# A change to a kernel

A Trainium2 kernel in raw Bass. Each change is traced through the code before it is run; then its result is given, and at the end why.

## The inputs

From the reference program:

~~~python
D_MODEL = 1024
BATCH = 1
SEQ = 512
DEPTH = 1
DA_HEADS = 8
DA_DH = 64
DA_QK = DA_HEADS * 2 * DA_DH
DA_V = DA_HEADS * 2 * DA_DH
DA_QBLOCK = 128
ROPE_THETA = 10000.0
GDN_HEADS = 8
GDN_DK = 128
GDN_DV = 128
GDN_QK = GDN_HEADS * GDN_DK
GDN_VW = GDN_HEADS * GDN_DV
GDN_CONV_DIM = 2 * GDN_QK + GDN_VW
CONV_K = 5
GDN_CHUNK = 64
N_EXPERTS = 16
EXPERT_FF = 2048
CAP_FACTOR = 2
NORM_EPS = 1e-6
IN_WIDTH = 2 * DA_QK + DA_V + GDN_CONV_DIM + GDN_VW + 4 * GDN_HEADS + 2 * D_MODEL
CHUNK = 64
BAND_PREV = 8
BAND = (BAND_PREV + 1) * CHUNK
REL_CLIP = 256
N_REL = REL_CLIP + CHUNK
W_A = D_MODEL // 2
HEAD_A = 64
H_A = W_A // HEAD_A
W_B = D_MODEL // 2
HEAD_B = 64
H_B = W_B // HEAD_B
DECAY_LORA = 64
A_LORA = 64
GATE_LORA = 128
D_FF = 4 * D_MODEL
ATT_COLS = 3 * W_A
RWKV_COLS = 3 * W_B + DECAY_LORA + A_LORA + GATE_LORA
GATE_COLS = 2 * D_MODEL
IN_COLS = ATT_COLS + RWKV_COLS + GATE_COLS
RMS_EPS = 1e-6
GN_EPS = HEAD_B * 1e-5
NEG_INF = -1e30
def setup_inputs(seed=0):
    out = dict(first_inputs(seed))
    for name, value in second_inputs(seed + 1).items():
        if name != "x":
            out[name + "_2"] = value
    return out
def setup_inputs(seed=0):
    import zlib
    import numpy as np
    out = dict(_drawn_inputs(seed))
    spreads = {}
    factors = {'gdn_norm_w': 3.597,
     'lambda_q1': 3.628,
     'lambda_k1': 8.0,
     'subln_w': 2.994,
     'norm2_w': 2.814,
     'lambda_k2': 2.856}
    for name, (base, spread) in spreads.items():
        noise = np.random.default_rng([zlib.crc32(name.encode()), seed]).standard_normal(out[name].shape)
        drawn = base * np.exp(spread * noise) if base else spread * noise
        out[name] = __import__('jax').numpy.asarray(drawn.astype(out[name].dtype))
    for name, factor in factors.items():
        out[name] = (out[name] * factor).astype(out[name].dtype)
    return out
~~~

## The kernel

This version passes the check below. Parts that the changes do not touch are left out, as marked.

~~~python
import math
from contextlib import ExitStack
import numpy as np
import concourse.bass as bass
from concourse import mybir
F32 = mybir.dt.float32
F32R = mybir.dt.float32r
ALU = mybir.AluOpType
ACT = mybir.ActivationFunctionType
AX = mybir.AxisListType
P = 128
T = 512
TC = T // P
D = 1024
DC = D // P
# ... lines 16 to 20 left out
FF = 2048
# ... lines 22 to 94 left out
CHAINS = (
# ... lines 96 to 101 left out
    "w_loaded0 256, w2_loaded0 352",
    "w_loaded1 256, w2_loaded1 352",
    "w_loaded2 256, w2_loaded2 336",
# ... lines 105 to 112 stand in the diff
    "n1_tp 8, n2_tp 8, n3_tp 8, n4_tp 8",
    "qk_proj 16, iv_c32_0 16, ro_logits 1, iv_c32_3 8, up_proj 32",
    "qk_rot 16, ab_turned 1, ro_turned 2, dn_proj 23",
# ... lines 116 to 124 left out
    "gn_turned 16, iv_mm2 12",
# ... lines 126 to 161 left out
    "gd_eg 4, t_rn 4",
    "gd_decay 16, t_exps 12",
# ... lines 164 to 173 stand in the diff
    "lam_sum 1, b_rc 16, dn_part 8",
    "n1_dg 4, wab_low 1, n2_second 4, n3_dg 4, n4_dg 4",
# ... lines 176 to 218 left out
    "sc_second0 4, g_bonus 4, g_yb 2, m2_lo 8",
# ... lines 220 to 227 left out
CHAIN_OF = {}
# ... lines 229 to 239 left out
M_HT = M_X + TC * D
M_RING = M_HT + DC * T
SLOT = DC * 256
SLOTS = 3
M_HI = M_RING + 2 * SLOT
M_DYN = M_HI + 2 * SLOT
# ... lines 246 to 248 left out
def build_program(nc, a):
    ctx = ExitStack()
    with ctx:
        sbuf_at = (nc.sbuf_base + 127) // 128 * 128
        S = nc.alloc_sbuf_tensor_at("S", [P, M_END], F32, offset=sbuf_at)
        PS = ctx.enter_context(nc.psum_tensor("PS", [P, 8, 512], F32))
        sems = {}
        def sem(name):
            first = CHAIN_OF.get(name, (name, 0))[0]
            if first not in sems:
                sems[first] = ctx.enter_context(nc.semaphore(first))
            return sems[first]
        def count(name, value):
            return sem(name), value + CHAIN_OF.get(name, (name, 0))[1]
        def at(off, *shape):
            n = 1
            for s in shape:
                n *= s
            v = S[:, off:off + n]
            if len(shape) == 2:
                v = v.rearrange("p (a b) -> p a b", a=shape[0])
            elif len(shape) == 3:
                v = v.rearrange("p (a b c) -> p a b c", a=shape[0], b=shape[1])
            return v
# ... lines 273 to 300 left out
        WH = [at(M_HI + s * SLOT, DC, 256) for s in range(2)]
# ... lines 302 to 341 left out
        def load(name, src, done, value):
            where[name] = len(loads)
            loads.append((src, done, value))
        for j in range(8):
            load(("qk", j), cols(a["w_in"], C_Q + 256 * j), "qk_proj", 2 * (j + 1))
# ... lines 347 to 354 left out
        for k in range(4):
            for n, (m, w, c) in enumerate(((2, a["w_in"], C_GATE_A), (3, a["w_in"], C_GATE_G),
# ... lines 357 to 360 left out
        def slot_of(name):
            n = where[name]
            third = M_DYN + (12288 if n < where[("m", 0, 2)] else 26624)
            return at(third if n % SLOTS == 2 else M_RING + (n % SLOTS) * SLOT, *((4, T) if name[0] in ("v", "o") else (DC, 256)))
        def await_slot(eng, name):
            n = where[name]
            eng.wait_ge(*count(f"w_loaded{n % SLOTS}", 16 * (n // SLOTS + 1)))
        splits = list(where)
        turn_of = {n: k for k, n in enumerate(splits)}
        r_blocks = {}
        def r32(v):
            g, o = divmod(v.offset - M_HT, SLOT)
            if g not in r_blocks:
                r_blocks[g] = nc.alloc_sbuf_tensor_at(f"r_block{g}", [P, SLOT], F32R, offset=sbuf_at + 4 * (M_HT + g * SLOT))
            return bass.AP(r_blocks[g][:, 0:1].tensor, o, [[SLOT, P]] + [list(d) for d in v.ap[1:]])
        def rounded(v):
            return r32(v).bitcast(F32)
# ... lines 378 to 382 left out
        def half_at(o, s):
            return at(o + s * SLOT, SLOT)
        def split_act(act, name):
# ... lines 386 to 389 left out
            if k >= 2:
                _, done, value = loads[where[splits[k - 2]]]
                act.wait_ge(*count(done, value))
            act.activation(r32(WH[k % 2]), slot_of(name), ACT.Copy).then_inc(sem("w_high"), 1)
        def split_pool(pool, name):
# ... lines 395 to 397 left out
            pool.wait_ge(*count("w_high", k + 1))
            w = slot_of(name)
            pool.tensor_tensor(r32(w), w, rounded(WH[k % 2]), ALU.subtract).then_inc(sem("w_low"), 1)
        def await_split(pe, name):
            pe.wait_ge(*count("w_low", turn_of[name] + 1))
        def parts_of(name):
            high = at(M_HI + turn_of[name] % 2 * SLOT, 4, T) if name[0] in ("v", "o") else WH[turn_of[name] % 2]
            return high, slot_of(name)
        def norm_bank(tag, dc):
            return dc
        def norm_act(act, tag, ready, weight, first=None):
# ... lines 409 to 421 left out
            if first:
                first()
            norm_out_act(act, tag, weight)
        SQ1 = at(M_DYN + 20480 + 2048, TC, D)
        def first_features_act(act):
            act.activation(warm, eps, ACT.Ln).then_inc(sem("n1_ln"), 1)
            split_act(act, ("qk", 0))
            act.wait_ge(*count("vec_in", 16))
            norm_out_act(act, "n1", "norm1")
            split_act(act, ("qk", 1))
# ... lines 432 to 467 left out
        def norm_low_dve(dve, tag, low, weight):
            for dc in range(DC):
                dve.wait_ge(*count(tag + "_ht", dc + 1))
                dve.scalar_tensor_tensor(r32(low[:, dc, :]), PS[:, dc, :], vec(weight, dc), rounded(HT[:, dc, :]),
                                         ALU.mult, ALU.subtract).then_inc(sem(tag + "_lo"), 1)
# ... lines 473 to 482 left out
        def keep_busy(pe, bank, n, width=256):
            for _ in range(n):
                pe.matmul(PS[:, bank, 0:width], ident, const("mask4")[:, 0:width], start=True, stop=True)
        def keep_warm(pe, bank, n):
            for _ in range(n):
                pe.matmul(PS[:, bank, 256:512], ident, const("mask4")[:, 0:256], start=True, stop=True)
        def feature_tile(pe, out, w, off, src):
            for dc in range(DC):
                mm = pe.matmul(out, w[:, dc, off:off + P], src[:, dc, :], start=(dc == 0), stop=(dc == DC - 1))
            return mm
        def split_tile(pe, out, w, off, low, arrive=None):
            high_w, low_w = w
            for dc in range(DC):
                if arrive:
                    pe.wait_ge(*count(arrive, dc + 1))
                wh, wl = (r32(v[:, dc, off:off + P]) for v in (high_w, low_w))
                pe.matmul(out, wh, r32(HT[:, dc, :]), start=(dc == 0), stop=False)
                pe.matmul(out, wh, r32(low[:, dc, :]), start=False, stop=False)
                mm = pe.matmul(out, wl, r32(HT[:, dc, :]), start=False, stop=(dc == DC - 1))
            return mm
        def split_tile_from(pe, out, w, off, high, low):
            high_w, low_w = w
            for dc in range(DC):
                wh, wl = (r32(v[:, dc, off:off + P]) for v in (high_w, low_w))
                pe.matmul(out, wh, r32(high[dc]), start=(dc == 0), stop=False)
                pe.matmul(out, wh, r32(low[:, dc, :]), start=False, stop=False)
                mm = pe.matmul(out, wl, r32(high[dc]), start=False, stop=(dc == DC - 1))
            return mm
        def split_tile_high(pe, out, w, off):
            for dc in range(DC):
                wh, wl = (r32(v[:, dc, off:off + P]) for v in w)
                pe.matmul(out, wh, r32(HT[:, dc, :]), start=(dc == 0), stop=False)
                pe.matmul(out, wl, r32(HT[:, dc, :]), start=False, stop=False)
        def split_tile_low(pe, out, w, off, low):
            for dc in range(DC):
                mm = pe.matmul(out, r32(w[0][:, dc, off:off + P]), r32(low[:, dc, :]), start=False, stop=(dc == DC - 1))
            return mm
        def wide_token_tile(pe, out, w, high, low, kh, tc):
            high_w, low_w = w
            s = slice(tc * P, (tc + 1) * P)
            for dc in range(4):
                hi = r32(high[:, 4 * kh + dc, s])
                pe.matmul(out, hi, r32(high_w[:, dc, :]), start=(kh == 0 and dc == 0), stop=False)
                pe.matmul(out, hi, r32(low_w[:, dc, :]), start=False, stop=False)
                mm = pe.matmul(out, r32(low[:, 4 * kh + dc, s]), r32(high_w[:, dc, :]), start=False, stop=(kh == 1 and dc == 3))
# ... lines 528 to 555 left out
        def attention_pe(pe):
            for p in range(16):
                if p % 2 == 0:
                    await_split(pe, ("qk", p // 2))
                if p >= 4:
                    pe.wait_ge(*count("qk_rot", p - 3))
                split_tile(pe, PS[:, p % 4, :], parts_of(("qk", p // 2)), P * (p % 2), HTL, "n1_lo" if p == 0 else None)\
# ... lines 563 to 751 left out
        def attention_dve(dve):
# ... lines 753 to 768 left out
            dve.tensor_tensor(r32(WABL), wab, rounded(WABH), ALU.subtract).then_inc(sem("wab_low"), 1)
            dve.wait_ge(*count("lam_exp", 1))
            dve.tensor_tensor(nlam, lam_e[:, 1:2], lam_e[:, 0:1], ALU.subtract).then_inc(sem("lam_diff"), 1)
# ... lines 772 to 1024 left out
        def inv_step_dve(dve, w, n, i):
# ... lines 1026 to 1036 left out
            dve.tensor_tensor(w["W"][:, :, s], w["W"][:, :, s], tmp, ALU.subtract).then_inc(sem(f"iv_step{l}"), 1)
# ... lines 1038 to 1060 left out
        def inv_x5_dve(dve, w, n):
            l, b = w["l"], w["bank"]
            for i, (src, dst) in enumerate(pairs_of(w)):
# ... lines 1064 to 1067 left out
                if i == 0:
                    s = slice(0, 32) if w["forward"] else slice(32, 64)
                    dve.wait_ge(*count(f"iv_asm{l}", 10 * n + 6))
                    dve.transpose(w["X64"][dst, :, s], blocks(w["XT"])[src, :, dst]).then_inc(sem(f"iv_asm{l}"), 1)
# ... lines 1072 to 1117 left out
        def turn_back_pe(pe, gr, places):
            for i in places:
                pe.wait_ge(*count("gn_scaled", 8 * gr + i + 1))
                if i == 0:
                    pe.wait_ge(*count("an_ot", AH))
                    pe.wait_ge(*count("zn_ln", (HG + 1) * gr))
# ... lines 1124 to 1473 left out
        def head_norms_act(act, gr):
            for d in range(2):
                act.wait_ge(*count(f"sc_second{d}", 2 * (gr + 1)))
            act.activation(warm, eps, ACT.Ln).then_inc(sem("zn_ln"), 1)
# ... lines 1478 to 1480 left out
            for hl in range(HG):
                act.wait_ge(*count("zn_sum", HG * gr + hl + 1))
                act.activation(ZN[gr][:, hl, :], PS[:, 2 + hl, :], ACT.Ln, bias=eps, scale=1.0 / P).then_inc(sem("zn_ln"), 1)
            for hl in range(HG):
                act.wait_ge(*count("zn_ln", (HG + 1) * gr + 1 + hl + 1))
                act.activation(ZN[gr][:, hl, :], ZN[gr][:, hl, :], ACT.Exp, scale=-0.5).then_inc(sem("zn_r"), 1)
        def head_norms_dve(dve, gr):
            for hl in range(HG):
                h = HG * gr + hl
                dve.wait_ge(*count("zn_r", h + 1))
# ... lines 1491 to 1547 left out
        def attention_low_pool(pool, s):
            pool.wait_ge(*count("ot_high", s + 1))
            o = half_at(M_DYN, s)
            pool.tensor_tensor(r32(o), o, rounded(half_at(M_DYN + 14336 - 2048 * s, 0)), ALU.subtract).then_inc(sem("ot_low"), 1)
# ... lines 1552 to 1636 left out
        def merge_act(act):
            for k in range(4):
                for m in (2, 3, 0, 1):
# ... lines 1640 to 1645 left out
                    for j in range(2):
                        g = MG_T[:, 2 * (m - 2) + j, :]
                        act.wait_ge(*count("mg_scaled", 4 * k + 2 * (m - 2) + j + 1))
                        act.activation(g, g, ACT.Tanh, scale=0.5)\
                            .then_inc(sem("mg_tanh"), 1)
            for j in range(1, 4):
                split_act(act, ("o", j))
            def first(tc):
# ... lines 1654 to 1667 left out
        def merge_dve(dve):
            for k in range(4):
# ... lines 1670 to 1675 left out
                for m in range(2):
                    for j in range(2):
                        dve.wait_ge(*count("mg_tanh", 4 * k + 2 * m + j + 1))
# ... lines 1679 to 1684 left out
                for j in range(2):
# ... lines 1686 to 1691 left out
                    dve.tensor_tensor(r32(MTL[n]), MG_N[:, j, :], rounded(MT[:, n, :]), ALU.subtract).then_inc(sem("mg_lo"), 1)
# ... lines 1693 to 1838 left out
        def moe_landed(i, k):
            _, done, value = place(0 if is_first(i) else 1, k)
            return count(done, value if is_first(i) else i * 64 + value)
        def moe_load(eng, i, k):
            kind, e, q = chunk_kind(k)
            o, done = moe_at(isinstance(i, int), k)
            if kind == "down":
                src, dst = wd_v[i, e, :, q, :, :], at(o, 4, D)
            else:
                src, dst = (wg_v if kind == "gate" else wu_v)[i, e, :, q, :, :], at(o, 2, FF)
            if not isinstance(i, int):
                src = src.rearrange("a p x n -> (a p) x n")
            eng.dma_start(dst, src).then_inc(sem(done), 16)
        def moe_loads(eng):
            for k in range(24):
                if k < FIRST:
                    for name, value in FREE[k]:
                        eng.wait_ge(*count(name, value))
# ... lines 1857 to 1884 left out
        def router_dve(dve):
# ... lines 1886 to 1891 left out
            dve.tensor_tensor(LOG, LOG, spread(rmax, NE), ALU.subtract).then_inc(sem("ro_shift"), 1)
# ... lines 1893 to 1930 left out
        def experts_pe(pe):
# ... lines 1932 to 2014 left out
            def body(i):
# ... lines 2016 to 2022 left out
                for b, sel in enumerate((SELW, SELW2)):
# ... lines 2024 to 2080 left out
        def experts_dve(dve):
# ... lines 2082 to 2085 left out
            def select(i, pos, done):
                if is_first(i):
                    pair = POS
                else:
                    dve.tensor_copy(flat2(POS2), pos).then_inc(sem("mo_pair"), 1)
                    dve.wait_ge(*count("mo_pair", done + 1))
# ... lines 2092 to 2150 left out
        def weighted_rows_pool(pool, tc):
            pool.wait_ge(*count("mo_acc", 8 * (PAIRS - 1) + 2 * (tc + 1)))
            if tc == 0:
                pool.wait_ge(*count("router_in", 32))
            if tc == 2:
                pool.wait_ge(*count("mo_acc", 8 * PAIRS))
            pool.tensor_tensor(XW[tc], X[:, tc, :], NORMF, ALU.mult).then_inc(sem("n3_w"), 1)
        def final1_act(act):
# ... lines 2159 to 2168 left out
            split2_act(act, ("qk", 0))
# ... lines 2170 to 2174 left out
            split2_act(act, ("qk", 1))
# ... lines 2176 to 2198 left out
        def spread_rates_pe(pe, tag, low):
            pe.wait_ge(*count(tag + "_dg", TC))
            pe.wait_ge(*count(low, DC))
# ... lines 2202 to 2208 left out
        B2 = M_DYN
        loads2 = []
        where2 = {}
        def load2(name, src, dst_shape, done, value):
            where2[name] = len(loads2)
            loads2.append((src, dst_shape, done, value))
# ... lines 2215 to 2218 left out
        for j in range(4):
            load2(("qk", j), cols2(a["w_in_2"], 256 * j), full, "b_qk", 2 * (j + 1))
# ... lines 2221 to 2226 left out
        MERGE2 = ((0, 0), (0, 1), (1, 0), (1, 3), (1, 1), (2, 2), (2, 0), (2, 3), (2, 1), (3, 2), (3, 0), (3, 3), (3, 1))
        def merged2(k, m):
            return 2 * MERGE2.index((k, m)) + 2
        for j, (k, m) in enumerate(EARLY_GATES2):
# ... lines 2231 to 2234 left out
        for k, m in MERGE2:
# ... lines 2236 to 2243 left out
                load2(("d", j), a["w_down_2"][0, 256 * j:256 * (j + 1), :].rearrange("(f p) n -> p f n", p=P), rows2,
                      "dn_proj", j + 1)
        def slot2(name):
            n = where2[name]
            third = B2 + 16384 if n < where2[("r", 0)] else M_X if n < where2[("m", 0, 0)] else B2 + 22528
            return at(third if n % SLOTS == 2 else M_RING + (n % SLOTS) * SLOT, *loads2[n][1])
        LOW3 = at(B2 + 24576, DC, T)
# ... lines 2251 to 2283 stand in the diff
            eng.wait_ge(*count(f"w2_loaded{n % SLOTS}", 16 * (n // SLOTS + 1)))
        x2_dram = nc.dram_tensor("x_between", (P, TC * D), F32, kind="Internal").ap()
# ... lines 2286 to 2302 left out
        rc2 = at(B2 + 19536, 32)
        EG2_OUT = [at(B2 + o + T * j, T) for o in (19968, 22016, 18432) for j in range(2)]
# ... lines 2305 to 2310 stand in the diff
            for p in range(8):
                dve.wait_ge(*count("b_qk", p + 1))
# ... lines 2313 to 2318 left out
        def band_pe(pe):
            for p in range(8):
                if p % 2 == 0:
                    await_split2(pe, ("qk", p // 2))
                if p >= 4:
                    pe.wait_ge(*count("b_qk_done", p - 3))
                split_tile(pe, PS[:, p % 4, :], parts2(("qk", p // 2)), P * (p % 2), LOW3, "n3_lo" if p == 0 else None).then_inc(sem("b_qk"), 1)
# ... lines 2326 to 2328 left out
            for kh in range(2):
                await_split2(pe, ("v", kh))
                for tc in range(TC):
                    wide_token_tile(pe, PS[:, 4 + tc, :], parts2(("v", kh)), HT, LOW3, kh, tc).then_inc(sem("b_v"), 1)
# ... lines 2333 to 2363 left out
            def early_gates(s):
                j, third = divmod(s - 1, 3)
# ... lines 2366 to 2368 left out
                high_w, low_w = parts2(name)
                if third == 0:
                    await_split2(pe, name)
                    if j:
                        pe.wait_ge(*count("eg2_done", j))
                for r in range(8 * third, 8 * third + 8):
# ... lines 2375 to 2378 left out
                if third == 2:
                    mm.then_inc(sem("eg2_proj"), 1)
            for s in range(UNITS2 + 4):
# ... lines 2382 to 2386 left out
                if s == UNITS2 + 3:
                    await_split2(pe, ("r", 0))
                    pe.wait_ge(*count("b_biased", UNITS2))
                    split_tile(pe, PS[:, 0, :], parts2(("r", 0)), 0, LOW3).then_inc(sem("r_proj"), 1)
                if s >= 4:
                    values(s - 4)
        def band_act(act):
            for p in range(8):
                if p % 2 == 0 and p:
                    split2_act(act, after2(("qk", p // 2)))
            for j in range(2):
                split2_act(act, after2(("v", j)))
# ... lines 2399 to 2401 left out
            split2_act(act, ("e", 1))
# ... lines 2403 to 2414 left out
            def output(m):
                act.wait_ge(*count("b_pv", TC * (m + 1)))
                act.activation(YAT[:, m, :], PS[:, 6, :], ACT.Copy).then_inc(sem("b_yat"), 1)
            act.wait_ge(*count("x2_kept", 16))
            for s in range(UNITS2 + 4):
                if s >= 8 and s % TC == 0:
                    output(s // TC - 2)
                if s >= 4 and s % 3 == 1:
# ... lines 2423 to 2425 left out
                    if j == 1:
                        split2_act(act, ("e", 2))
                    if j == 3:
                        split2_act(act, ("r", 0))
# ... lines 2430 to 2434 left out
        def band_dve(dve):
# ... lines 2436 to 2445 left out
            for u, (m, tc) in enumerate(BAND):
# ... lines 2447 to 2477 left out
        cmid, cend, e_mid, e_end, e_rest = (small(4, TC) for _ in range(5))
# ... lines 2479 to 2487 left out
        def turn_pe(pe, n, src):
            if n >= 2:
                pe.wait_ge(*count("t_tok", n - 1 if n < 4 else n))
            for tc in range(TC):
                mm = pe.transpose(PS[:, turned_bank(n), block_of(tc)], src[:, block_of(tc)], ident)
# ... lines 2493 to 2509 left out
        def shift_pe(pe):
# ... lines 2511 to 2519 left out
            for i in range(1, 14):
                if i % 2 == 0:
                    await_split2(pe, ("r", i // 2))
                if i >= 4:
                    pe.wait_ge(*count("r_shift", i - 3))
                split_tile(pe, PS[:, i % 4, :], parts2(("r", i // 2)), P * (i % 2), LOW3).then_inc(sem("r_proj"), 1)
# ... lines 2526 to 2544 left out
        def shift_act(act):
            def gates(m):
                for w, (dst, bias) in enumerate(((LW, s_w0h), (AG, s_a0h))):
# ... lines 2548 to 2560 left out
            for i in range(14):
                t = R_ORDER[i]
                if i % 2 == 0 and i < 12:
                    split2_act(act, ("r", i // 2 + 1))
# ... lines 2565 to 2601 left out
        def shift_dve(dve):
            def decays(m):
# ... lines 2604 to 2616 left out
                dve.tensor_tensor(Cg, Cg, spread(cmid[:, m, :], P), ALU.subtract).then_inc(sem("t_cs"), 1)
                dve.tensor_tensor(e_rest[:, m, :], cend[:, m, :], cmid[:, m, :], ALU.subtract).then_inc(sem("t_ends"), 1)
                dve.wait_ge(*count("t_cs", 2 * m + 1))
                dve.tensor_tensor(LW[:, m, :], C, LW[:, m, :], ALU.subtract).then_inc(sem("t_cs"), 1)
# ... lines 2621 to 2679 left out
        SCO = at(M_HI, 4, H2, T)
# ... lines 2681 to 2686 left out
        LNR = at(M_HI + 2048, 2, WA)
        BNS = at(M_HI, TC, WA)
        SQS = at(M_HI + 3072, H2, 64)
# ... lines 2690 to 2699 left out
        LATE = half_lane(2, slice(HG, 2 * HG), at(B2 + 21504, HG, T), B2 + 14336, B2 + 19456, B2 + 27648, M_RING, 0)
        EARLY = half_lane(3, slice(0, HG), SELECT2, B2 + 14848, B2 + 20480, B2 + 27904, M_RING + 2048, 4)
# ... lines 2702 to 2843 left out
        def state_pe(pe):
            heads = [(h, h // 2, h % 2) for h in range(H2)]
            def values(c, bank, part, first, last):
                for h, m, d in heads:
                    mm = pe.matmul(PS[:, bank + d, 64 * m:64 * m + 64], SCO[:, part, h, block_of(c)],
                                   VT[:, c, 64 * h:64 * h + 64], start=(first and h < 2), stop=(last and h >= 6))
                return mm
            def states(c, bank, part, first):
                for h, m, d in heads:
                    s = slice(64 * d, 64 * d + 64)
                    mm = pe.matmul(PS[:, bank + d, 64 * m:64 * m + 64], AR[m][s, c, part, :],
                                   HS_[s, m, :], start=(first and h < 2), stop=(not first and h >= 6))
# ... lines 2856 to 2864 left out
            for c in range(TC):
# ... lines 2866 to 2883 left out
                pe.wait_ge(*count("s_sa_copied", c + 1))
# ... lines 2885 to 2889 left out
                for h, m, d in heads:
                    mm = pe.matmul(PS[:, 2 + d, 64 * m:64 * m + 64], SCO[:, 1, h, block_of(c)],
# ... lines 2892 to 2897 stand in the diff
                act.wait_ge(*count("s_sa", c + 1))
# ... lines 2899 to 2904 stand in the diff
            def bonus_values(half):
                h = slice(4 * half, 4 * half + 4)
# ... lines 2907 to 2915 left out
            def spreads(c):
# ... lines 2917 to 2921 left out
                dve.scalar_tensor_tensor(y, spread(gm[:, g], 64), -1.0 / 64, y, ALU.mult, ALU.add).then_inc(sem("g_cent"), 1)
                dve.wait_ge(*count("g_cent", c + 1))
# ... lines 2924 to 2929 stand in the diff
                    if c:
                        dve.wait_ge(*count("s_faded", c))
# ... lines 2932 to 2945 left out
                spreads(c)
                if c < 2:
# ... lines 2948 to 2953 stand in the diff
            mm.then_inc(sem("g_gate"), 1)
        def rout_pe(pe):
# ... lines 2956 to 2959 left out
            keep_warm(pe, 2, 6)
            for m in range(4):
# ... lines 2962 to 2968 stand in the diff
        def rout_act(act):
            act.activation(warm, eps, ACT.Ln).then_inc(sem("g_ln"), 1)
            act.wait_ge(*count("g_var", TC))
# ... lines 2972 to 2980 stand in the diff
            dve.wait_ge(*count("g_gate", 2))
            dve.wait_ge(*count("g_cent", TC))
            rstd = grid(gv, TC)
            for half in range(2):
# ... lines 2985 to 2990 left out
                dve.tensor_tensor(y, y, every(LNR[:, 0, c], TC), ALU.mult).then_inc(sem("g_step"), 1)
                dve.wait_ge(*count("g_step", n + half + 2))
# ... lines 2993 to 2998 stand in the diff
        def out2_tile(pe, out, w, kh, tc):
            s = slice(tc * P, (tc + 1) * P)
            for dc in range(4):
                hi = r32(MT[:, 4 * kh + dc, s])
                pe.matmul(out, hi, r32(w[0][:, dc, :]), start=(kh == 0 and dc == 0), stop=False)
                pe.matmul(out, hi, r32(w[1][:, dc, :]), start=False, stop=False)
# ... lines 3005 to 3023 stand in the diff
                    pe.wait_ge(*count("m2_done", 4 * (k - 1) + 2 * (m + 1)))
                if k and m >= 2:
                    pe.wait_ge(*count("m2_scaled", 4 * (k - 1) + 2 * (m - 1)))
                for j in range(2):
# ... lines 3028 to 3030 left out
                    else:
                        mm = split_tile(pe, out, parts2(("m", k, m)), P * j, LOW3G)
                    mm.then_inc(sem("m2_proj"), 1)
            pe.wait_ge(*count("m2_lo", DC // 2))
            for j in range(4):
                half, kh = divmod(j, 2)
                await_split2(pe, ("o", j))
                if j == 1:
                    pe.wait_ge(*count("m2_lo", DC))
                for tc in range(TC):
                    if j == 0:
                        pe.wait_ge(*count("m2_done", 13 + tc))
# ... lines 3043 to 3053 stand in the diff
                        act.activation(gate, gate, ACT.Tanh, scale=0.5, bias=s_gbh[:, g:g + 1]).then_inc(sem("m2_tanh"), 1)
            for j in range(1, 4):
                split2_act(act, ("o", j))
# ... lines 3057 to 3068 left out
        def merge2_dve(dve):
            for k in range(4):
                for m in range(2):
# ... lines 3072 to 3081 left out
                    for j in range(2):
# ... lines 3083 to 3085 left out
                        if m and k:
                            dve.wait_ge(*count("m2_lo", 2 * k - 1 + j))
                        dve.scalar_tensor_tensor(dst, MG_T[:, 2 * m + j, :], 1.0, PS[:, 2 * m + j, :], ALU.add, ALU.mult)\
                            .then_inc(sem("m2_done"), 1)
                for j in range(2):
# ... lines 3091 to 3096 left out
                    dve.tensor_tensor(r32(MTL2[n]), MG_N2[:, j, :], rounded(MT[:, n, :]), ALU.subtract).then_inc(sem("m2_lo"), 1)
# ... lines 3098 to 3103 left out
        def rows_of(U, tc):
            return U[tc] if isinstance(U, list) else U[:, tc, :]
# ... lines 3106 to 3120 left out
        FT = D_FF // P
        FH = FT // 2
# ... lines 3123 to 3128 left out
        def ffn_pe(pe):
# ... lines 3130 to 3138 left out
            for hf in range(2):
                for t in range(FH * hf, FH * hf + FH):
                    if t % 2 == 0:
                        await_split2(pe, ("u", t // 2))
# ... lines 3143 to 3146 left out
                    split_tile(pe, PS[:, t % 4, :], parts2(("u", t // 2)), P * (t % 2), LOW4, None if t else "n4_lo")\
# ... lines 3148 to 3153 left out
                for f in range(FH * hf, FH * hf + FH - 2 * hf):
                    if f % 2 == 0:
                        await_split2(pe, ("d", f // 2))
                    pe.wait_ge(*count("up_lo", f + 1))
                    wh, wl = parts2(("d", f // 2))
                    first, last = f % FH == 0, f % FH == FH - 1
                    for n in range(8):
# ... lines 3161 to 3163 left out
                        pe.matmul(PS[:, n, :], uh, r32(grid(wh.rearrange("p a b -> p (a b)"), 2)[:, f % 2, s]),
                                  start=first, stop=False)
                        pe.matmul(PS[:, n, :], uh, r32(wl[:, f % 2, s]), start=False, stop=False)
                        mm = pe.matmul(PS[:, n, :], ul, r32(grid(wh.rearrange("p a b -> p (a b)"), 2)[:, f % 2, s]),
# ... lines 3168 to 3170 left out
            await_split2(pe, ("d", FT // 2 - 1))
            pe.wait_ge(*count("up_lo", FT))
            wh, wl = parts2(("d", FT // 2 - 1))
            for n in range(8):
                tc, s = n // 2, slice(512 * (n % 2), 512 * (n % 2) + 512)
                for f in range(2):
                    uh, ul = r32(U1H[:, FH - 2 + f, block_of(tc)]), r32(U1L[:, FH - 2 + f, block_of(tc)])
                    high = r32(grid(wh.rearrange("p a b -> p (a b)"), 2)[:, f, s])
                    pe.matmul(PS[:, n, :], uh, high, start=False, stop=False)
                    pe.matmul(PS[:, n, :], uh, r32(wl[:, f, s]), start=False, stop=False)
                    mm = pe.matmul(PS[:, n, :], ul, high, start=False, stop=(f == 1))
                mm.then_inc(sem("dn_proj"), 1)
        def ffn_act(act):
            split2_act(act, ("u", 0))
            norm_out_act(act, "n4", "pre_ffn")
            split2_act(act, ("u", 1))
# ... lines 3187 to 3193 left out
            for hf in range(2):
                for t in range(FH * hf, FH * hf + FH):
                    if t % 2 == 0 and t:
                        split2_act(act, after2(("u", t // 2)))
                for j in range(8 * hf, 8 * hf + 8):
                    if after2(("d", j)):
                        split2_act(act, after2(("d", j)))
# ... lines 3201 to 3218 left out
        def ffn_dve(dve):
# ... lines 3220 to 3222 left out
            for t in range(FT):
# ... lines 3224 to 3235 left out
                dve.tensor_tensor(r32(U1L[:, t % FH, :]), r, rounded(hi), ALU.subtract).then_inc(sem("up_lo"), 1)
# ... lines 3237 to 3280 left out
            merge2_dve(dve)
            ffn_dve(dve)
# ... lines 3283 to 3295 stand in the diff
                if n == 2:
                    rows_on = bass.AP(toe_dram.tensor, P - 1, [[TOE, P], [P * (TOE + 1), H2], [1, T]])
                    sp.wait_ge(*count("ext_out", 16))
                    sp.dma_start(TB, rows_on).then_inc(sem("toe_in"), 16)
                if n == where2[("e", 0)]:
# ... lines 3301 to 3303 left out
                    for s in range(2):
                        sp.dma_start(low2_dram[:, s * SLOT:(s + 1) * SLOT], rounded(half_at(B2 + 24576, s)))\
                            .then_inc(sem("low2_out"), 16)
                if n == where2[("r", 1)]:
                    sp.dma_start(W2[0:64, :], a["w2_2"][0]).then_inc(sem("lora_in"), 16)
                    sp.dma_start(A2[64:128, :], a["a2_2"][0]).then_inc(sem("lora_in"), 16)
                for j in range(3):
                    if n == where2[("r", j + 1)]:
# ... lines 3312 to 3314 left out
                if n == where2[("r", 2)]:
                    sp.wait_ge(*count("x2_kept", 16))
                if n == where2[("m", 0, 0)]:
# ... lines 3318 to 3320 left out
                    sp.wait_ge(*count("iv_mm2", 12))
# ... lines 3322 to 3324 left out
                if n == where2[("m", 0, 1)]:
                    sp.wait_ge(*count("s_y", TC))
                    sp.dma_start(S[:, B2 + 8192:B2 + 8192 + 4 * T], eg2_dram[:, 0:4 * T]).then_inc(sem("eg2_back"), 16)
                if n == where2[("m", 1, 1)]:
                    sp.wait_ge(*count("m2_done", 2))
                    sp.dma_start(S[:, B2 + 8192:B2 + 8192 + 2 * T], eg2_dram[:, 4 * T:6 * T]).then_inc(sem("eg2_back"), 16)
                if n == where2[("o", 3)]:
# ... lines 3332 to 3334 left out
                if n == where2[("d", 0)]:
                    sp.wait_ge(*count("pn1_x", TC))
                    sp.dma_start(ROWF, a["rows"][2].unsqueeze(0).to_broadcast([P, D])).then_inc(sem("rowf_in"), 16)
                if n >= SLOTS:
                    sp.wait_ge(*count(loads2[n - SLOTS][2], loads2[n - SLOTS][3]))
                sp.dma_start(slot2(list(where2)[n]), src).then_inc(sem(f"w2_loaded{n % SLOTS}"), 16)
# ... lines 3341 to 3347 left out
        def _(sp):
            first = list(where)
            sp.dma_start(slot_of(first[0]), loads[0][0]).then_inc(sem("w_loaded0"), 16)
# ... lines 3351 to 3355 left out
            sp.dma_start(slot_of(first[1]), loads[1][0]).then_inc(sem("w_loaded1"), 16)
# ... lines 3357 to 3363 left out
            for n, (src, done, value) in enumerate(loads):
                if n == where[("v", 0)]:
                    sp.wait_ge(*count("n1_lo", DC))
                    for s in range(2):
                        sp.dma_start(htl_dram[:, s * SLOT:(s + 1) * SLOT], rounded(half_at(M_DYN + 16384, s)))\
                            .then_inc(sem("low_out"), 16)
                if n == where[("g", 0, 2)]:
# ... lines 3371 to 3377 left out
                    for s in range(2):
# ... lines 3379 to 3381 left out
                        sp.dma_start(ot_dram[:, s * SLOT:(s + 1) * SLOT], half_at(M_DYN, s)).then_inc(sem("ot_out"), 16)
# ... lines 3383 to 3402 left out
                if n >= SLOTS:
                    sp.wait_ge(*count(loads[n - SLOTS][1], loads[n - SLOTS][2]))
                sp.dma_start(slot_of(list(where)[n]), src).then_inc(sem(f"w_loaded{n % SLOTS}"), 16)
# ... lines 3406 to 3411 left out
        def _(pe):
# ... lines 3413 to 3419 left out
        def _(act):
# ... lines 3421 to 3429 left out
        def _(dve):
# ... lines 3431 to 3445 left out
        def _(pool):
# ... lines 3447 to 3450 left out
def host_layout(inputs):
# ... lines 3452 to 3456 left out
    parts = {
# ... lines 3458 to 3464 left out
    out["vectors"] = np.ascontiguousarray(np.concatenate([parts[n] for n in VEC], axis=1))
# ... lines 3466 to 3484 left out
~~~

## The check

Each version is built for the chip and then run in the instruction-level simulator with its race detector on. The run must end, and the outputs must be finite and agree with the reference within bounds. A version can fail by a data race, a semaphore race, a deadlock, NaN or inf, wrong values, a read of memory that it has not written, or a refusal by the build. The simulator fills memory that was never written with NaN and refuses most reads of bytes that still belong to an earlier tile.

## Change 1, to the kernel above

~~~diff
--- before.py
+++ after.py
@@ -105,8 +105,8 @@
     "n1_lo 8, n3_lo 8, n4_lo 8",
     "low_out 32, low2_out 32",
     "low_back 64, low2_back 32",
-    "w_high 48, w2_high 57",
-    "w_low 48, w2_low 57",
+    "w_high 48, w2_high 65",
+    "w_low 48, w2_low 65",
     "gct_out 32, ot_out 32, x2_kept 16, eg2_out 48, eg2_back 32",
     "ot_back 16, mo_once0 16, x2_back 32",
     "x_back 16, mo_once1 16, stored 64",
@@ -164,10 +164,10 @@
     "sc_first0 4, t_tok 12",
     "sc_first1 4, t_ends_exp 3",
     "zn_sq 8, og_high 4, s_rhs_copied 4",
-    "zn_ln 10, s_sa_copied 4",
-    "zn_r 8, g_sq 4",
+    "zn_ln 10, s_sa_copied 4, g_ybl 4",
+    "zn_r 8, y_lo 4, g_sq 4",
     "z_tanh 8, og_low 4, g_ln 3",
-    "mg_tanh 16, g_ybt 4",
+    "mg_tanh 16, y_hi 1, g_ybt 4",
     "ext_set 3, b_masked 1",
     "eps_set 2, b_biased 16, iv_zero2 2",
     "prepared 4, b_negmax 16, iv_sel2 1",
@@ -2251,33 +2251,43 @@
         LOW3G = LOW3
         LOW4 = at(B2 + 16384, DC, T)
         low2_dram = nc.dram_tensor("low_parts_2", (P, DC * T), F32, kind="Internal").ap()
-        splits2 = [n for n in where2 if n[0] in ("qk", "v", "e", "r", "u", "d", "o") or (n[0] == "m" and n[2] >= 2)]
+        splits2 = list(where2)
         turn2 = {n: k for k, n in enumerate(splits2)}
+        def narrow2(name):
+            return name[0] == "m" and name[2] < 2
+        full2 = [n for n in splits2 if not narrow2(n)]
+        turn_full2 = {n: k for k, n in enumerate(full2)}
+        def high2(name):
+            if narrow2(name):
+                w = slot2(name)
+                return at(w.offset + SLOT // 2, 4, 256)
+            return WH[turn_full2[name] % 2]
         def after2(name):
             k = turn2[name] + 1
             return splits2[k] if k < len(splits2) else None
         def split2_act(act, name):
-            k = turn2[name]
             await2(act, name)
-            if k >= 2:
-                _, _, done, value = loads2[where2[splits2[k - 2]]]
+            if not narrow2(name) and turn_full2[name] >= 2:
+                _, _, done, value = loads2[where2[full2[turn_full2[name] - 2]]]
                 act.wait_ge(*count(done, value))
-            act.activation(r32(WH[k % 2]), slot2(name), ACT.Copy).then_inc(sem("w2_high"), 1)
+            act.activation(r32(high2(name)), slot2(name), ACT.Copy).then_inc(sem("w2_high"), 1)
+        def split2_pool(pool, name):
+            w = slot2(name)
+            if name == ("o", 1):
+                pool.wait_ge(*count("m2_lo", DC))
+            if name in (("qk", 0), ("qk", 1)):
+                for tc in range(2 * name[1], 2 * name[1] + 2):
+                    weighted_rows_pool(pool, tc)
+            pool.wait_ge(*count("w2_high", turn2[name] + 1))
+            pool.tensor_tensor(r32(w), w, rounded(high2(name)), ALU.subtract).then_inc(sem("w2_low"), 1)
         def splits2_pool(pool, kinds):
             for name in splits2:
                 if name[0] in kinds:
-                    k, w = turn2[name], slot2(name)
-                    if name == ("o", 1):
-                        pool.wait_ge(*count("m2_lo", DC))
-                    if name in (("qk", 0), ("qk", 1)):
-                        for tc in range(2 * name[1], 2 * name[1] + 2):
-                            weighted_rows_pool(pool, tc)
-                    pool.wait_ge(*count("w2_high", k + 1))
-                    pool.tensor_tensor(r32(w), w, rounded(WH[k % 2]), ALU.subtract).then_inc(sem("w2_low"), 1)
+                    split2_pool(pool, name)
         def await_split2(pe, name):
             pe.wait_ge(*count("w2_low", turn2[name] + 1))
         def parts2(name):
-            high = at(M_HI + turn2[name] % 2 * SLOT, 4, T) if name[0] in ("v", "o") else WH[turn2[name] % 2]
+            high = at(M_HI + turn_full2[name] % 2 * SLOT, 4, T) if name[0] in ("v", "o") else high2(name)
             return high, slot2(name)
         def await2(eng, name):
             n = where2[name]
@@ -2305,6 +2315,7 @@
         eg2_dram = nc.dram_tensor("early_gates_2", (P, EG2 * T), F32, kind="Internal").ap()
         VT = at(M_X, TC, WA)
         YAT = at(M_X + 2048, 4, T)
+        YAH = at(B2 + 2048, 4, T)
         BAND = [(m, tc) for m in range(4) for tc in (3, 0, 2, 1)]
         UNITS2 = len(BAND)
         def band_features_dve(dve):
@@ -2892,6 +2903,7 @@
                                    SA_[:, 64 * h:64 * h + 64], start=False, stop=(h >= 6))
                 mm.then_inc(sem("s_out"), 1)
         def state_act(act):
+            act.activation(r32(YAH), YAT, ACT.Copy).then_inc(sem("y_hi"), 1)
             for c in range(TC):
                 act.wait_ge(*count("s_rhs", c + 1))
                 act.activation(grid(SP_.rearrange("p a b -> p (a b)"), 2), PS[:, 0:2, 0:256], ACT.Copy).then_inc(sem("s_rhs_copied"), 1)
@@ -2899,6 +2911,8 @@
                 if c:
                     act.wait_ge(*count("s_out", c))
                 act.activation(SA_, PS[:, 4, :], ACT.Copy, scale=-1.0).then_inc(sem("s_sa_copied"), 1)
+                if c == 1:
+                    split2_act(act, ("m", 0, 0))
         def state_dve(dve):
             def col(t, c):
                 return spread(t[:, :, c], 64)
@@ -2924,6 +2938,9 @@
                 dve.tensor_tensor(SQS, y, y, ALU.mult).then_inc(sem("g_sq"), 1)
                 dve.wait_ge(*count("g_sq", c + 1))
                 dve.tensor_reduce(gv[:, g], SQS, AX.X, ALU.add).then_inc(sem("g_var"), 1)
+            dve.wait_ge(*count("y_hi", 1))
+            for m in range(4):
+                dve.tensor_tensor(r32(YAT[:, m, :]), YAT[:, m, :], rounded(YAH[:, m, :]), ALU.subtract).then_inc(sem("y_lo"), 1)
             for c in range(TC):
                 if c < TC - 1:
                     dve.wait_ge(*count("s_up", c + 1))
@@ -2948,6 +2965,7 @@
                     for half in range(2):
                         (bonus_shift if c else bonus_values)(half)
         YBT = at(B2 + 15360, 4, T)
+        YBL = at(B2 + 17408, 4, T)
         def rwkv_gates_pe(pe, tcs):
             for tc in tcs:
                 mm = pe.matmul(PS[:, 4 + tc, :], SIG[:, block_of(tc)], G2, start=True, stop=True)
@@ -2962,7 +2980,7 @@
                 if m % 2 == 0:
                     pe.wait_ge(*count("g_yb", m // 2 + 1))
                 if m >= 2:
-                    pe.wait_ge(*count("g_ybt", m - 1))
+                    pe.wait_ge(*count("g_ybl", m - 1))
                 for tc in range(TC):
                     mm = pe.transpose(PS[:, 2 + m % 2, block_of(tc)], YTOK[:, tc, block_of(m)], ident)
                 mm.then_inc(sem("g_turned"), 1)
@@ -2972,9 +2990,11 @@
             act.activation(gl_, gv, ACT.Ln, bias=s_gneps, scale=1.0 / 64).then_inc(sem("g_ln"), 1)
             act.wait_ge(*count("g_ln", 2))
             act.activation(gv, gl_, ACT.Exp, scale=-0.5).then_inc(sem("g_ln"), 1)
+            for name in (("m", 0, 1), ("m", 1, 0)):
+                split2_act(act, name)
             for m in range(4):
                 act.wait_ge(*count("g_turned", m + 1))
-                act.activation(YBT[:, m, :], PS[:, 2 + m % 2, :], ACT.Copy).then_inc(sem("g_ybt"), 1)
+                act.activation(r32(YBT[:, m, :]), PS[:, 2 + m % 2, :], ACT.Copy).then_inc(sem("g_ybt"), 1)
         def rout_dve(dve):
             dve.wait_ge(*count("g_ln", 3))
             dve.wait_ge(*count("g_bonus", 4))
@@ -2993,6 +3013,10 @@
                 dve.tensor_tensor(y, y, BNS[:, :, c], ALU.add).then_inc(sem("g_step"), 1)
                 dve.wait_ge(*count("g_step", n + half + 3))
                 dve.tensor_tensor(y, y, PS[:, 4:8, c], ALU.mult).then_inc(sem("g_yb"), 1)
+            for m in range(4):
+                dve.wait_ge(*count("g_ybt", m + 1))
+                dve.tensor_tensor(r32(YBL[:, m, :]), PS[:, 2 + m % 2, :], rounded(YBT[:, m, :]), ALU.subtract)\
+                    .then_inc(sem("g_ybl"), 1)
         UT = at(B2 + 15360, TC, D)
         ROWM = at(B2 + 25600, D)
         MTL2 = [at(B2 + (12288 + T * k if k < 4 else T * (k - 4)), T) for k in range(DC)]
@@ -3005,19 +3029,23 @@
                 mm = pe.matmul(out, r32(MTL2[4 * kh + dc][:, s]), r32(w[0][:, dc, :]), start=False, stop=(kh == 1 and dc == 3))
             return mm
         def half_tile(pe, k, m, j):
-            w, src = slot2(("m", k, m)), (YAT, YBT)[m]
+            out, parts, (high, low) = PS[:, 2 * m + j, :], parts2(("m", k, m)), ((YAH, YAT), (YBT, YBL))[m]
             for dc in range(4):
-                mm = pe.matmul(PS[:, 2 * m + j, :], w[:, dc, P * j:P * j + P], src[:, dc, :], start=(dc == 0), stop=(dc == 3))
+                wh, wl = (r32(v[:, dc, P * j:P * j + P]) for v in parts)
+                pe.matmul(out, wh, r32(high[:, dc, :]), start=(dc == 0), stop=False)
+                pe.matmul(out, wh, r32(low[:, dc, :]), start=False, stop=False)
+                mm = pe.matmul(out, wl, r32(high[:, dc, :]), start=False, stop=(dc == 3))
             return mm
         def first_merge_pe(pe):
-            await2(pe, ("m", 0, 0))
+            pe.wait_ge(*count("y_lo", 4))
+            await_split2(pe, ("m", 0, 0))
             for j in range(2):
                 half_tile(pe, 0, 0, j).then_inc(sem("m2_proj"), 1)
         def merge2_pe(pe):
             for k, m in MERGE2[1:]:
                 if (k, m) == (0, 1):
-                    pe.wait_ge(*count("g_ybt", 4))
-                (await2 if m < 2 else await_split2)(pe, ("m", k, m))
+                    pe.wait_ge(*count("g_ybl", 4))
+                await_split2(pe, ("m", k, m))
                 if (k, m) == (1, 3):
                     pe.wait_ge(*count("low2_back", 32))
                 if k and m < 2:
@@ -3043,11 +3071,12 @@
                     out2_tile(pe, PS[:, 4 * half + tc, :], parts2(("o", j)), kh, tc).then_inc(sem("o2_proj"), 1)
         def merge2_act(act):
             split2_act(act, ("m", 1, 3))
-            ahead = {(1, 2): ("m", 2, 2), (1, 3): ("m", 2, 3), (2, 3): ("m", 3, 2), (3, 2): ("m", 3, 3), (3, 3): ("o", 0)}
+            ahead = {(1, 3): (("m", 1, 1), ("m", 2, 2)), (2, 2): (("m", 2, 0), ("m", 2, 3)), (2, 3): (("m", 2, 1), ("m", 3, 2)),
+                     (3, 2): (("m", 3, 0), ("m", 3, 3)), (3, 3): (("m", 3, 1), ("o", 0))}
             for k in range(4):
                 for m in (2, 3):
-                    if (k, m) in ahead:
-                        split2_act(act, ahead[k, m])
+                    for name in ahead.get((k, m), ()):
+                        split2_act(act, name)
                     for j in range(2):
                         g, gate = 8 * (m - 2) + 2 * k + j, MG_T[:, 2 * (m - 2) + j, :]
                         act.wait_ge(*count("m2_scaled", 4 * k + 2 * (m - 2) + j + 1))
@@ -3283,13 +3312,17 @@
         def block2_pool(pool):
             splits2_pool(pool, ("qk", "v", "e", "r"))
             units_pool(pool)
+            split2_pool(pool, ("m", 0, 0))
             pool.wait_ge(*count("low2_out", 32))
             pool.wait_ge(*count("s_y", TC))
             pool.wait_ge(*count("g_gate", 2))
             for s in range(2):
                 pool.dma_start(r32(half_at(B2 + 24576, s)), low2_dram[:, s * SLOT:(s + 1) * SLOT])\
                     .then_inc(sem("low2_back"), 16)
-            splits2_pool(pool, ("m", "o", "u", "d"))
+            pool.wait_ge(*count("g_yb", 2))
+            for k, m in MERGE2[1:]:
+                split2_pool(pool, ("m", k, m))
+            splits2_pool(pool, ("o", "u", "d"))
         def block2_sp(sp):
             sp.wait_ge(*count("mo_used", 24 * PAIRS))
             for n, (src, shape, done, value) in enumerate(loads2):
~~~

### Trace

1. Hunks in order.
 - Chains: `w2_high`/`w2_low` go from 57 to 65. `g_ybl 4` follows `s_sa_copied`, `y_lo 4` goes before `g_sq`, and `y_hi 1` before `g_ybt`.
 - Splits: every block-2 load is now split. Narrow `m` loads keep their high part in the upper half of their own slot, and `full2` drives the two `WH` buffers.
 - `YAH = at(B2 + 2048, 4, T)`.
 - `state_act`: copy of `YAT` to `YAH` at the head, and a split of `("m",0,0)` at c == 1.
 - `state_dve`: `YAT` becomes its own low part, increment `y_lo`.
 - `YBL = at(B2 + 17408, 4, T)`. `rout_pe` waits `g_ybl`, `rout_act` splits two loads and rounds `YBT`, `rout_dve` writes `YBL`.
 - `half_tile` becomes three products. The merge waits, the `ahead` table and the pool order change.

2. Counts. `MERGE2` has 13 entries, 8 with m < 2. The list is 4 qk + 2 v + 3 e + 7 r + 13 m + 4 o + 16 u + 16 d = 65, and 57 + 8 = 65. The constants agree.

3. Does the Activation order match `turn2`? The list runs m00, m01, m10, m13, m11, m22, m20, m23, m21, m32, m30, m33, m31, o0. Activation issues m00 at c == 1, m01 and m10 in `rout_act`, m13 at the start of the merge. At (1,3) come m11, m22; at (2,2) m20, m23; at (2,3) m21, m32; at (3,2) m30, m33; at (3,3) m31, o0. The sequences are identical, and the pool uses `MERGE2[1:]` after its own m00.

4. Can the merge form a cycle? With 16 loads in front, m00 is n = 16, slot 1; m01 is slot 2; m10 slot 0; m13 slot 1 after m00 is done. At (1,3), m11 (n = 20) needs m01 done and m22 needs m10 done; the PE runs (1,0) once `m2_done` reaches 2, which needs only k = 0 tanh. At (2,2), m20 needs m13 and m23 needs m11, whose PE tile waits `m2_done` 4. At (3,3), m31 needs m32, released by `m2_scaled` 10, and o0 needs m30, released by `m2_done` 10, from the tanh of (2,2). Every request looks back at finished work, so no cycle appears. For m00 in the state loop, SP shows `iv_mm2` 12; the neighbouring lines are left out. `s_y` is first visibly waited at m01, and `rout_act` asks for m01 only after the state.

5. Layout of narrow highs. `SLOT` is 2048 and 4 × 256 = 1024 elements, so the high part begins at 1024 and ends at 2048. In `r32`, o = 1024 with a 1024 extent stays in one block. The third slot B2 + 22528 is a multiple of 2048 past `M_HT`. `YAT` gives g = -1, o = 0, a valid address. Other users of the upper halves lie in left-out lines.

6. Chains. `y_lo` occupies 9 to 12 and `g_sq` 13 to 16, both incremented by the Vector engine, the four `y_lo` before the c loop. `y_hi` is 17 and `g_ybt` 18 to 21, both from Activation; `g_ybt` follows `g_turned`, which depends on `g_yb` and so on the `y_hi` waiter. `g_ybl` starts only after `g_ln` 3, which Activation issues after `s_sa_copied` 4. The waits keep distinct meanings.

7. PSUM in `rout`. For m = 0, PE fills bank 2, Activation reads it, and Vector waits `g_ybt` 1 before reading bank 2 while Activation may read bank 3. PE refills bank 2 for m = 2 only after `g_ybl` 1, so that line closes the collision. Vector finishes both `g_yb` increments before this loop, so PE's wait for `g_yb` 2 is met. The `YBL` subtraction has one PSUM input and an SBUF output, a legal form.

8. Who owns the `YAH` bytes while the state runs? `M_DYN = M_HI + 2 * SLOT` and `B2 = M_DYN`, so B2 = M_HI + 4096. `SCO = at(M_HI, 4, H2, T)` has 4 parts of 8 × 512 = 4096 elements: `heads` covers m up to 3 at 64 columns each, and `VT` is indexed `64 * h` within 512, so `H2` is 8. Part 0 is M_HI to M_HI + 4096, part 1 is B2 to B2 + 4096. Head h of part 1 starts at B2 + 512h, so heads 4 to 7 fill B2 + 2048 to B2 + 4096. That is exactly `YAH`.

9. Is part 1 still live then? `state_pe` issues `pe.matmul(PS[:, 2 + d, 64 * m:64 * m + 64], SCO[:, 1, h, block_of(c)], ...` with `SA_` for all eight heads in every chunk, before `s_out`. The new copy is the first line of `state_act`, ahead of its wait for `s_rhs` 1. At c = 0, h = 4 the read is B2 + 2048 to B2 + 2176, now attention output of `YAT[:, 0, 0:128]`. At c = 1, h = 5 it is B2 + 2688 to B2 + 2816, and at c = 3, h = 7 it is B2 + 3968 to B2 + 4096. All lie in `YAH`. Nothing printed rewrites the scores between copy and reads.

10. Race or stale data? Each PE read follows `pe.wait_ge(*count("s_sa_copied", c + 1))`. Activation increments that after the `YAH` copy on its strict FIFO queue, and its later instructions also wait on `s_rhs` and `s_sa`. The copy is therefore ordered before these reads: PE deterministically reads attention outputs as scores. Against the writers of part 1 the new copy has no wait of its own. Those writers and Activation's last waits before the state are left out, so a write-write race is possible but not shown.

11. Effect. The replaced operand is finite, initialised data, so no NaN follows. The products with `SA_` enter the outputs of heads 4 to 7 in all four chunks, with unmasked, unrelated numbers. They are copied into `YTOK`, where the group norm only centres and rescales them, after which they go into `YBT` and the merge. This is far beyond a rounding difference.

12. Remaining: SP's reload at B2 + 8192 waits `s_y` TC, which fits part 3 of the scores being live until then; `YAH` has no such wait. `MTL2[4..7]` ends at B2 + 2048, clear of `YAH`. `YBT` and `YBL` end at B2 + 19456, and `UT` covers them only later.

13. Weighing: counts, turn order, merge progress and the `rout` banks hold. The overwrite of score part 1, heads 4 to 7, occurs on every schedule and should surface as finite wrong outputs. A reported race on the same bytes with an unseen score writer is the second candidate, and a pass would need those scores to be dead, which the PE line contradicts.

Verdict before the run: it gives wrong values (chance of passing: 6 in 100).

### Result

The version read memory that it had not written, or went out of bounds.

~~~text
RuntimeError: Attempt to read data for sbuf tensor S_49 (id: 6) accessed memory that's potentially conflicting with
  - r_block7_4290 (line 374, 
~~~

## Trying a fix

Steps 8 and 9 found it: `r_block7` starts at M_HT + 7 * SLOT = B2 + 2048, `YAH`; the refused `S` read is likely `SCO[:, 1, h]`. The message is cut after line 374. `YAH` must be written after `s_out` 4, with `y_lo` following `g_sq`.

~~~diff
--- before.py
+++ after.py
@@ -166,5 +166,5 @@
     "zn_sq 8, og_high 4, s_rhs_copied 4",
     "zn_ln 10, s_sa_copied 4, g_ybl 4",
-    "zn_r 8, y_lo 4, g_sq 4",
+    "zn_r 8, g_sq 4, y_lo 4",
     "z_tanh 8, og_low 4, g_ln 3",
     "mg_tanh 16, y_hi 1, g_ybt 4",
@@ -2904,5 +2904,4 @@
                 mm.then_inc(sem("s_out"), 1)
         def state_act(act):
-            act.activation(r32(YAH), YAT, ACT.Copy).then_inc(sem("y_hi"), 1)
             for c in range(TC):
                 act.wait_ge(*count("s_rhs", c + 1))
@@ -2914,4 +2913,6 @@
                 if c == 1:
                     split2_act(act, ("m", 0, 0))
+            act.wait_ge(*count("s_out", TC))
+            act.activation(r32(YAH), YAT, ACT.Copy).then_inc(sem("y_hi"), 1)
         def state_dve(dve):
             def col(t, c):
@@ -2939,7 +2940,4 @@
                 dve.wait_ge(*count("g_sq", c + 1))
                 dve.tensor_reduce(gv[:, g], SQS, AX.X, ALU.add).then_inc(sem("g_var"), 1)
-            dve.wait_ge(*count("y_hi", 1))
-            for m in range(4):
-                dve.tensor_tensor(r32(YAT[:, m, :]), YAT[:, m, :], rounded(YAH[:, m, :]), ALU.subtract).then_inc(sem("y_lo"), 1)
             for c in range(TC):
                 if c < TC - 1:
@@ -2965,4 +2963,7 @@
                     for half in range(2):
                         (bonus_shift if c else bonus_values)(half)
+            dve.wait_ge(*count("y_hi", 1))
+            for m in range(4):
+                dve.tensor_tensor(r32(YAT[:, m, :]), YAT[:, m, :], rounded(YAH[:, m, :]), ALU.subtract).then_inc(sem("y_lo"), 1)
         YBT = at(B2 + 15360, 4, T)
         YBL = at(B2 + 17408, 4, T)
~~~

The last matmul on score part 1 comes before `s_out` 4, which the copy now awaits, so no score read meets `r_block7`. Vector subtracts after its chunk loop; the chain gives `g_sq` 9 to 12 and `y_lo` 13 to 16. Risks lie in left-out lines: another merge tile may use B2 + 2048 to B2 + 4096, the upper half of a narrow slot may be occupied, or `first_merge_pe` may stand before work that the Vector loop needs. A pass is more likely than not. Chance of passing: 72 in 100.

The patched version passed the check.

The pass confirms that the message goes once the `YAH` copy and the subtraction follow the chunk loops; the patched version was not run on a chip. It cures the fault and gives up the overlap of both with the state chunks. The order after `s_out` 4 is needed at this address; a buffer on bytes that hold no live data would not need it. The chain swap was not tested alone, and the read's place was guessed as likely.

## Why change 1 failed

Bytes that hold live scores may be reused only after their last reader: part 1 of `SCO = at(M_HI, 4, H2, T)` is read in each chunk of `state_pe`. `r32` writes through a tensor of its own, while `SCO` is a view of `S`, and the check refuses a read across the two.

The earlier kernel had no `YAH`, so no such copy could overwrite the scores. By the code, a chip would be harmed too wherever the copy lands after the scores are written: attention data would stand in for scores (not run).

The trace in hindsight. Steps 8 and 9 found the overlap and the live reads, and step 10 rightly put the copy before those reads. Its "deterministically" and step 13's "on every schedule" claim more than the printed lines show, since step 10 itself leaves the order of the copy against the score writers open. Step 13's forecast of "finite wrong outputs" was wrong. It took the effect that step 11 describes as one that the simulator would let happen, without asking under which tensor name the bytes were last written.

The printed `r32` allocates `r_block{g}` as a separate tensor over the same memory. The check as stated refuses most reads of bytes that still belong to an earlier tile, and that refusal comes before any output is compared.

The possible write-write race of step 10 was not reported. In the patched version the copy waits for `s_out` at `TC`, after the last score reads, and so also after the writes that those reads depend on.

To carry over. When a change puts a new buffer in reused memory, list every later read of those bytes and the tensor name it uses. In this simulator, a live value overwritten through one alias and read through another ends, for most reads, in a refused read, before outputs are compared.
